# Reworked tail of the last MoE layer: final expert's down projection in plain fp32, merged with the closing RMS norm and the output writes

A Trainium2 kernel in Tile, reviewed for correctness before it was run.

## The reference

~~~python
import math
import jax, jax.numpy as jnp
from jax import lax
import numpy as np
D_MODEL = 1024
BATCH = 1
SEQ = 1024
DEPTH = 2
CTX_LEN = 256
GRID_W = 64
MIX_WIDTH = D_MODEL
ATTN_HEADS = 4
ATTN_QK_DIM = 64
ATTN_V_DIM = 2 * ATTN_QK_DIM
Q_W = ATTN_HEADS * 2 * ATTN_QK_DIM
ATTN_WIDTH = ATTN_HEADS * ATTN_V_DIM
CONV_WIDTH = MIX_WIDTH - ATTN_WIDTH
CONV_GROUPS = 8
CONV_K = 3
K_OFF = Q_W
V_OFF = 2 * Q_W
B_OFF = V_OFF + ATTN_WIDTH
C_OFF = B_OFF + CONV_WIDTH
X_OFF = C_OFF + CONV_WIDTH
EVEN_IN = X_OFF + CONV_WIDTH
CHUNK = 128
CMLP_GROUPS = 4
CMLP_WIDTH = MIX_WIDTH
N_EXPERTS = 16
EXPERT_HIDDEN = D_MODEL
CAPACITY_FACTOR = 2
ROPE_THETA = 10000.0
NORM_EPS = 1e-6
Q_BLOCK = 128
N_EVEN = (DEPTH + 1) // 2
N_ODD = DEPTH // 2
kernel_name = "hybrid_diffattn_shortconv_chunkmlp_ecmoe_dit"
def _rms(x, g):
    xf = x.astype(jnp.float32)
    y = xf * lax.rsqrt(jnp.mean(xf * xf, axis=-1, keepdims=True) + NORM_EPS)
    return y.astype(x.dtype) * g
def _modulate(h, shift, scale):
    return h * (1 + scale) + shift
def _ctx_needed_after(l):
    return any(j % 2 == 0 for j in range(l + 1, DEPTH))
def _axial_rope_tables(n):
    rows = n // GRID_W
    row = jnp.repeat(jnp.arange(rows), GRID_W).astype(jnp.float32)
    col = jnp.tile(jnp.arange(GRID_W), rows).astype(jnp.float32)
    half = ATTN_QK_DIM // 2
    inv = 1.0 / (ROPE_THETA ** (jnp.arange(0, half, 2, dtype=jnp.float32) / half))
    ang_r = row[:, None] * inv
    ang_c = col[:, None] * inv
    ang = jnp.concatenate([ang_r, ang_r, ang_c, ang_c], axis=-1)
    return jnp.cos(ang), jnp.sin(ang)
def _apply_rope(x, cos, sin):
    quarter = ATTN_QK_DIM // 4
    xs = x.reshape(x.shape[:-1] + (2, 2, quarter))
    rot = jnp.stack([-xs[..., 1, :], xs[..., 0, :]], axis=-2).reshape(x.shape)
    cb = cos[None, :, None, None, :]
    sb = sin[None, :, None, None, :]
    return (x.astype(jnp.float32) * cb + rot.astype(jnp.float32) * sb).astype(x.dtype)
def _diff_attention(q, k, v, lam):
    bsz, n, heads, _, d = q.shape
    nb = n // Q_BLOCK
    qb = q.reshape(bsz, nb, Q_BLOCK, heads, 2, d).transpose(1, 0, 3, 4, 2, 5)
    kt = k.transpose(0, 2, 3, 1, 4)
    vt = v.transpose(0, 2, 1, 3)
    scale = d ** -0.5
    def one_block(q_blk):
        s = jnp.einsum('bhmqd,bhmkd->bhmqk', q_blk, kt).astype(jnp.float32) * scale
        p = jax.nn.softmax(s, axis=-1)
        a = p[:, :, 0] - lam * p[:, :, 1]
        return jnp.einsum('bhqk,bhkv->bhqv', a.astype(vt.dtype), vt)
    o = lax.map(one_block, qb)
    return o.transpose(1, 0, 3, 2, 4).reshape(bsz, n, heads, -1)
def _short_conv(u, w):
    n = u.shape[1]
    pad = CONV_K // 2
    up = jnp.pad(u, ((0, 0), (pad, pad), (0, 0)))
    return sum(up[:, i:i + n] * w[i] for i in range(CONV_K))
def _diff_heads(qp, kp, vp, lam, subln, lam_init, cos=None, sin=None, k_prefix=None, v_prefix=None):
    bsz, n, _ = qp.shape
    q = qp.reshape(bsz, n, ATTN_HEADS, 2, ATTN_QK_DIM)
    k = kp.reshape(bsz, kp.shape[1], ATTN_HEADS, 2, ATTN_QK_DIM)
    v = vp.reshape(bsz, vp.shape[1], ATTN_HEADS, ATTN_V_DIM)
    if cos is not None:
        q = _apply_rope(q, cos, sin)
        k = _apply_rope(k, cos, sin)
    if k_prefix is not None:
        k = jnp.concatenate([k_prefix, k], axis=1)
        v = jnp.concatenate([v_prefix, v], axis=1)
    o = _diff_attention(q, k, v, lam)
    o = _rms(o, subln) * (1.0 - lam_init)
    return o.reshape(bsz, n, ATTN_WIDTH)
def _even_mixer(h, hc, w_in, lam_p, subln, conv_w, cos, sin, lam_init, ctx_out):
    bsz, m = hc.shape[0], hc.shape[1]
    lam = (jnp.exp(jnp.sum(lam_p[0] * lam_p[1]).astype(jnp.float32))
           - jnp.exp(jnp.sum(lam_p[2] * lam_p[3]).astype(jnp.float32)) + lam_init)
    p = h @ w_in
    q, k, v, gb, gc, xs = jnp.split(p, [K_OFF, V_OFF, B_OFF, C_OFF, X_OFF], axis=-1)
    if ctx_out:
        pc = hc @ w_in
        qc, kc, vc, gbc, gcc, xsc = jnp.split(pc, [K_OFF, V_OFF, B_OFF, C_OFF, X_OFF], axis=-1)
    else:
        kvc = hc @ w_in[:, K_OFF:B_OFF]
        kc, vc = jnp.split(kvc, [V_OFF - K_OFF], axis=-1)
    kc_h = kc.reshape(bsz, m, ATTN_HEADS, 2, ATTN_QK_DIM)
    vc_h = vc.reshape(bsz, m, ATTN_HEADS, ATTN_V_DIM)
    attn = _diff_heads(q, k, v, lam, subln, lam_init, cos, sin, kc_h, vc_h)
    conv = gb * _short_conv(gc * xs, conv_w)
    mix = jnp.concatenate([attn, conv], axis=-1)
    mix_c = None
    if ctx_out:
        attn_c = _diff_heads(qc, kc, vc, lam, subln, lam_init)
        conv_c = gbc * _short_conv(gcc * xsc, conv_w)
        mix_c = jnp.concatenate([attn_c, conv_c], axis=-1)
    return mix, mix_c
def _chunk_mlp(h, w_in, v_norm, w_s, b_s):
    bsz, n, _ = h.shape
    p = jax.nn.gelu(h @ w_in, approximate=False)
    u, v = jnp.split(p, 2, axis=-1)
    v = _rms(v, v_norm)
    gw = CMLP_WIDTH // CMLP_GROUPS
    vc = v.reshape(bsz, n // CHUNK, CHUNK, CMLP_GROUPS, gw)
    s = jnp.einsum('gij,bcjgw->bcigw', w_s, vc) + b_s.T[None, None, :, :, None]
    return u * s.reshape(bsz, n, CMLP_WIDTH)
def _expert_choice_moe(h, w_r, w_gate, w_up, w_down):
    bsz, n, d = h.shape
    cap = CAPACITY_FACTOR * n // N_EXPERTS
    probs = jax.nn.softmax((h @ w_r).astype(jnp.float32), axis=-1)
    vals, idx = lax.top_k(jnp.swapaxes(probs, 1, 2), cap)
    xs = jax.vmap(lambda hb, ib: hb[ib])(h, idx)
    a = jnp.einsum('becd,edf->becf', xs, w_gate)
    b = jnp.einsum('becd,edf->becf', xs, w_up)
    y = jnp.einsum('becf,efd->becd', jax.nn.silu(a) * b, w_down) * vals[..., None].astype(h.dtype)
    return jax.vmap(lambda yb, ib: jnp.zeros((n, d), yb.dtype).at[ib.reshape(-1)].add(yb.reshape(-1, d)))(y, idx)
def setup_inputs(seed: int = 0) -> dict:
    key = jax.random.key(seed)
    ks = jax.random.split(key, 24)
    nrm = lambda k, shape, s: jax.random.normal(k, shape, jnp.float32) * s
    D = D_MODEL
    return {
        "x": nrm(ks[0], (BATCH, SEQ, D), 1.0),
        "c": nrm(ks[1], (BATCH, D), 1.0),
        "ctx": nrm(ks[2], (BATCH, CTX_LEN, D), 1.0),
        "c_ctx": nrm(ks[3], (D,), 1.0),
        "w_mod": nrm(ks[4], (DEPTH, D, 6 * D), 0.5 * D ** -0.5),
        "b_mod": nrm(ks[5], (DEPTH, 6 * D), 0.02),
        "norm1": 1.0 + nrm(ks[6], (DEPTH, D), 0.02),
        "norm2": 1.0 + nrm(ks[7], (DEPTH, D), 0.02),
        "even_w_in": nrm(ks[8], (N_EVEN, D, EVEN_IN), D ** -0.5),
        "even_lambda": nrm(ks[9], (N_EVEN, 4, ATTN_QK_DIM), 0.1),
        "even_subln": 1.0 + nrm(ks[10], (N_EVEN, ATTN_V_DIM), 0.02),
        "even_conv_w": nrm(ks[11], (N_EVEN, CONV_K, CONV_WIDTH), CONV_K ** -0.5),
        "odd_w_in": nrm(ks[12], (N_ODD, D, 2 * CMLP_WIDTH), D ** -0.5),
        "odd_v_norm": 1.0 + nrm(ks[13], (N_ODD, CMLP_WIDTH), 0.02),
        "odd_w_s": nrm(ks[14], (N_ODD, CMLP_GROUPS, CHUNK, CHUNK), CHUNK ** -0.5),
        "odd_b_s": 1.0 + nrm(ks[15], (N_ODD, CMLP_GROUPS, CHUNK), 0.01),
        "w_out": nrm(ks[16], (DEPTH, MIX_WIDTH, D), MIX_WIDTH ** -0.5),
        "w_router": nrm(ks[17], (DEPTH, D, N_EXPERTS), D ** -0.5),
        "w_gate": nrm(ks[18], (DEPTH, N_EXPERTS, D, EXPERT_HIDDEN), D ** -0.5),
        "w_up": nrm(ks[19], (DEPTH, N_EXPERTS, D, EXPERT_HIDDEN), D ** -0.5),
        "w_down": nrm(ks[20], (DEPTH, N_EXPERTS, EXPERT_HIDDEN, D), EXPERT_HIDDEN ** -0.5),
        "final_norm": 1.0 + nrm(ks[21], (D,), 0.02),
    }
def reference(x, c, ctx, c_ctx, w_mod, b_mod, norm1, norm2, even_w_in, even_lambda, even_subln,
              even_conv_w, odd_w_in, odd_v_norm, odd_w_s, odd_b_s, w_out, w_router, w_gate, w_up,
              w_down, final_norm):
    n_lat = x.shape[1]
    cos, sin = _axial_rope_tables(n_lat)
    xc = ctx
    sc_c = jax.nn.silu(c)
    sc_ctx = jax.nn.silu(c_ctx)
    for l in range(DEPTH):
        ctx_out = _ctx_needed_after(l)
        need_c = (l % 2 == 0) or ctx_out
        mod = sc_c @ w_mod[l] + b_mod[l]
        sh1, scl1, g1, sh2, scl2, g2 = jnp.split(mod[:, None, :], 6, axis=-1)
        h = _modulate(_rms(x, norm1[l]), sh1, scl1)
        if need_c:
            modc = sc_ctx @ w_mod[l] + b_mod[l]
            csh1, cscl1, cg1, csh2, cscl2, cg2 = jnp.split(modc, 6)
            hc = _modulate(_rms(xc, norm1[l]), csh1, cscl1)
        if l % 2 == 0:
            e = l // 2
            lam_init = 0.8 - 0.6 * math.exp(-0.3 * l)
            mix, mix_c = _even_mixer(h, hc, even_w_in[e], even_lambda[e], even_subln[e],
                                     even_conv_w[e], cos, sin, lam_init, ctx_out)
        else:
            o = l // 2
            mix = _chunk_mlp(h, odd_w_in[o], odd_v_norm[o], odd_w_s[o], odd_b_s[o])
            mix_c = _chunk_mlp(hc, odd_w_in[o], odd_v_norm[o], odd_w_s[o], odd_b_s[o]) if ctx_out else None
        x = x + g1 * (mix @ w_out[l])
        h2 = _modulate(_rms(x, norm2[l]), sh2, scl2)
        x = x + g2 * _expert_choice_moe(h2, w_router[l], w_gate[l], w_up[l], w_down[l])
        if ctx_out:
            xc = xc + cg1 * (mix_c @ w_out[l])
            hc2 = _modulate(_rms(xc, norm2[l]), csh2, cscl2)
            xc = xc + cg2 * _expert_choice_moe(hc2, w_router[l], w_gate[l], w_up[l], w_down[l])
    return _rms(x, final_norm)
_first_inputs = setup_inputs
def setup_inputs(seed=0):
    import zlib
    import numpy as np
    out = dict(_first_inputs(seed))
    spreads = {}
    factors = {'norm1': 4.277,
     'norm2': 6.365,
     'even_lambda': 8.0,
     'even_subln': 8.0,
     'odd_v_norm': 8.0,
     'odd_b_s': 8.0,
     'final_norm': 2.751}
    for name, (base, spread) in spreads.items():
        noise = np.random.default_rng([zlib.crc32(name.encode()), seed]).standard_normal(out[name].shape)
        drawn = base * np.exp(spread * noise) if base else spread * noise
        out[name] = __import__('jax').numpy.asarray(drawn.astype(out[name].dtype))
    for name, factor in factors.items():
        out[name] = (out[name] * factor).astype(out[name].dtype)
    return out
_drawn_inputs = setup_inputs
def setup_inputs(seed=0):
    import zlib
    import numpy as np
    out = dict(_drawn_inputs(seed))
    spreads = {}
    factors = {'even_subln': 20.885,
     'odd_v_norm': 156.166,
     'odd_b_s': 200.0,
     'final_norm': 21.797,
     'norm2': 4.083}
    for name, (base, spread) in spreads.items():
        noise = np.random.default_rng([zlib.crc32(name.encode()), seed]).standard_normal(out[name].shape)
        drawn = base * np.exp(spread * noise) if base else spread * noise
        out[name] = __import__('jax').numpy.asarray(drawn.astype(out[name].dtype))
    for name, factor in factors.items():
        out[name] = (out[name] * factor).astype(out[name].dtype)
    return out
~~~

## The kernel before

This version passed the check below.

Parts that the change does not touch are left out, as marked.

~~~python
from contextlib import ExitStack, nullcontext
import concourse.bass as bass
import concourse.tile as tile
from concourse import mybir
F32 = mybir.dt.float32
F32R = mybir.dt.float32r
BF = mybir.dt.bfloat16
I32 = mybir.dt.int32
AF = mybir.ActivationFunctionType
OP = mybir.AluOpType
AX = mybir.AxisListType
PSUM = bass.MemoryType.PSUM
DRAM = bass.MemoryType.DRAM
P = 128
D = 1024
KC = 8
SEQ = 1024
NT = 8
CTX = 256
NCT = 2
HEADS = 4
NE = 16
CAP = 128
EPS = 1e-6
ARENA = 52 * 1024 - 64
SHAPES = {
    "sizes": (D, SEQ, CTX),
}
AHEAD = 4
LASTP = 6
ADDS = 3, 6
GROUPS = {3: (0, 4), 5: (4, 2), 6: (6, 1), 7: (7, 1)}
HOLD = 36, 36
SYNC = mybir.DependencyInfo(mybir.DependencyClass.Sync, mybir.DependencyReason.DATA)
# ... lines 35 to 43 left out
class Arena:
    def __init__(self, nc, ctx, words):
        self.nc = nc
        self.base = (nc.sbuf_base + 63) // 64 * 64
        ctx.enter_context(nc.sbuf_tensor("arena", [P, words], F32))
# ... lines 49 to 51 left out
        self.zone = {}
    def _find(self, words, lo, hi, at=False, pack=False):
        grid = min(words & -words, 1024)
        best = None
# ... lines 56 to 68 left out
    def words(shape, dt):
# ... lines 70 to 72 left out
        return n, ((n if dt != BF else (n + 1) // 2) + 15) // 16 * 16
    def _zone(self, words, zone, pack=False):
        z = self.zone[zone]
        found = [self._find(words, lo, hi, pack=pack) for lo, hi in (z if isinstance(z[0], tuple) else (z,))]
        return min((f for f in found if f is not None), default=None)
    def room(self, shape, zone):
        return self._zone(self.words(shape, F32)[1], zone) is not None
    def alloc(self, shape, dt=F32, zone="work", at=None, pack=False):
        n, words = self.words(shape, dt)
        if zone == "work" and words <= 64:
            zone = "tiny"
        if at is not None:
            best = self._find(words, at, at + words, True)
        else:
            best = self._zone(words, zone, pack or zone in ("raw", "rows"))
        if best is None:
            raise RuntimeError(f"no room for {words} in {zone} {at} {self.zone.get(zone)}: {self.segs}")
        off = best[1]
# ... lines 91 to 102 left out
    def _take(self, off, words):
        out = []
        for s, n, t in self.segs:
            e = s + n
            if e <= off or s >= off + words:
                out.append([s, n, t])
                continue
            if s < off:
                out.append([s, off - s, t])
            if e > off + words:
                out.append([off + words, e - off - words, t])
        self.segs = out
    def release(self, off, words):
        self.clock += 1
        self.segs.append([off, words, self.clock])
        self.segs.sort()
class Net:
    def __init__(self, tc, ctx, a, out, manual=False):
# ... lines 121 to 123 left out
        ps = ctx.enter_context(tc.tile_pool(name="ps", bufs=1, space=PSUM))
        dr = ctx.enter_context(tc.tile_pool(name="dr", bufs=1, space=DRAM))
        self.A = Arena(self.nc, ctx, ARENA)
        self.PS = ps.tile([P, 8, 512], F32, name="psum")
        self.X = dr.tile([SEQ, D], F32, name="xbuf")
        self.H2 = dr.tile([SEQ, D], F32, name="h2buf")
        self.QD = dr.tile([NT, P, HEADS, 4, P], F32, name="qbuf")
        self.MD = dr.tile([NT, P, KC, 2, P], F32, name="mixbuf")
        self.MR = dr.tile([2, 6, D], F32, name="modrows")
        self.dbg = {}
    def bank(self, b, n=1):
        return self.PS[:, b:b + n, :].rearrange("p a b -> p (a b)")
    def split(self, hi, lo, src, eng=None):
        copy = self.nc.scalar.copy(hi, src)
        return copy, (eng or self.nc.vector).tensor_tensor(out=lo, in0=src, in1=hi.bitcast(F32), op=OP.subtract)
    def queued(self, *behind):
        with ExitStack() as stack:
            for i in behind:
                stack.enter_context(self.tc.issue_after(i.ins))
            return stack.pop_all()
    def bcast_load(self, dst, src_row, n):
        self.nc.sync.dma_start(dst, bass.AP(tensor=src_row.tensor, offset=src_row.offset,
                                            ap=[[0, P], [1, n]]))
    def rsqrt(self, *pairs):
        nc, A = self.nc, self.A
        w = A.alloc([2 * len(pairs)])
        rows = [(*p, *(w[:, 2 * j + i:2 * j + i + 1] for i in range(2))) if len(p) == 2 else p
                for j, p in enumerate(pairs)]
        for d, s, v, t in rows:
            nc.vector.tensor_scalar(v, s, 0.5 / D, 0.5 * EPS, op0=OP.mult, op1=OP.add)
        for d, s, v, t in rows:
            nc.vector.tensor_scalar(d.bitcast(I32), v.bitcast(I32), -0.5, float(0x5F3759DF - 0x400000),
                                    op0=OP.mult, op1=OP.add)
        for _ in range(3):
            for d, s, v, t in rows:
                if d.shape[-1] > 1:
                    nc.vector.tensor_tensor(out=t, in0=d, in1=v, op=OP.mult)
                    nc.vector.tensor_tensor(out=t, in0=t, in1=d, op=OP.mult)
                else:
                    nc.vector.scalar_tensor_tensor(t, d, v, d, op0=OP.mult, op1=OP.mult)
            for d, s, v, t in rows:
                nc.vector.scalar_tensor_tensor(d, t, 1.5, d, op0=OP.subtract, op1=OP.mult, reverse0=True)
        w.free()
    def constants(self):
        nc, A, a = self.nc, self.A, self.a
        self.ident = A.alloc([P], zone="const")
        ij = A.alloc([P])
        nc.gpsimd.iota(ij.ap.bitcast(I32), pattern=[[1, P]], base=0, channel_multiplier=-1)
        nc.vector.tensor_scalar(self.ident.ap, ij.ap.bitcast(I32), 0.0, None, op0=OP.is_equal)
        self.upto = A.alloc([P], BF, zone="const")
        nc.vector.tensor_scalar(self.upto.ap, ij.ap.bitcast(I32), 0.0, None, op0=OP.is_ge)
        ij.free()
        self.ones = A.alloc([P], BF, zone="const")
        nc.vector.memset(self.ones.ap, 1.0)
        self.onec = A.alloc([1], zone="const")
        nc.vector.memset(self.onec.ap, 1.0)
        self.iota = A.alloc([P], BF, zone="const")
        nc.gpsimd.iota(self.iota.ap, pattern=[[1, P]], base=1, channel_multiplier=0,
                       allow_small_or_imprecise_dtypes=True)
        self.part = A.alloc([1], zone="const")
        nc.gpsimd.iota(self.part.ap, pattern=[[0, 1]], base=0, channel_multiplier=1,
                       allow_small_or_imprecise_dtypes=True)
        rows = A.alloc([P])
        nc.vector.memset(rows.ap, 0.0)
        def put(r, n, ap):
            nc.sync.dma_start(rows[r:r + n, :], ap)
        put(0, 8, a["c"].rearrange("o (k p) -> (o k) p", p=P))
        put(8, 8, a["c_ctx"].rearrange("(k p) -> k p", p=P))
        put(16, 16, a["norm1"].rearrange("l (k p) -> (l k) p", p=P))
        put(32, 12, a["even_conv_w"].rearrange("o i (k p) -> (o i k) p", p=P))
        put(44, 1, a["even_subln"])
        for l in range(2):
            put(48 + 16 * l, 16, a["b_mod"][l, 0:2 * D].rearrange("(k p) -> k p", p=P))
        pt = self.bank(7)[:, :P]
        nc.tensor.transpose(pt, rows.ap, self.ident.ap)
        self.cols = A.alloc([P], zone="const")
        nc.scalar.copy(self.cols.ap, pt)
        rows.free()
        self.sc = A.alloc([2, KC], zone="const")
        nc.scalar.activation(self.sc.ap, self.cols[:, 0:16].rearrange("p (s k) -> p s k", s=2), AF.Silu)
        self.subln = A.alloc([1], zone="const")
        nc.vector.tensor_scalar(self.subln.ap, self.cols[:, 44:45], 1.0 - 0.2, None, op0=OP.mult)
        lam = A.alloc([4, 64])
        self.bcast_load(lam.ap, a["even_lambda"], 256)
        pr = A.alloc([2, 64])
        v = lam.ap.rearrange("p (a b) n -> p a b n", a=2)
        nc.vector.tensor_tensor(out=pr.ap, in0=v[:, :, 0], in1=v[:, :, 1], op=OP.mult)
        s2 = A.alloc([2])
        nc.vector.tensor_reduce(out=s2.ap, in_=pr.ap, axis=AX.X, op=OP.add)
        e2 = A.alloc([2])
        nc.scalar.activation(e2.ap, s2.ap, AF.Exp)
        self.neglam = A.alloc([1], zone="const")
        nc.vector.tensor_tensor(out=self.neglam.ap, in0=e2[:, 1:2], in1=e2[:, 0:1], op=OP.subtract)
        nc.vector.tensor_scalar(self.neglam.ap, self.neglam.ap, -0.2, None, op0=OP.add)
        for b in (lam, pr, s2, e2):
            b.free()
    def first_mods(self):
        nc, A, a = self.nc, self.A, self.a
        rows = self.PS[0:2, 4:6, :]
        acc = A.alloc([2, D])
        for k in range(KC):
            w = A.alloc([2 * D], zone="big")
            nc.sync.dma_start(w.ap, a["w_mod"][0, k * P:(k + 1) * P, 0:2 * D])
            for j in range(2):
                nc.tensor.matmul(rows[:, j, :], self.sc[:, :, k], w[:, j * 512:(j + 1) * 512],
                                 start=(k == 0), stop=(k == KC - 1))
            for i in range(2):
                if k == 0:
                    nc.vector.tensor_scalar(acc[:, i], w[:, D:], self.sc[:, i, k:k + 1], None, op0=OP.mult)
                else:
                    nc.vector.scalar_tensor_tensor(acc[:, i], w[:, D:], self.sc[:, i, k:k + 1], acc[:, i],
                                                   op0=OP.mult, op1=OP.add)
            w.free()
        pc = self.bank(3)[:, :32].rearrange("p (s j) -> p s j", s=2)
        for i in range(2):
            for j in range(8):
                nc.tensor.matmul(pc[:, i, 8 + j:9 + j], acc[:, i, j * P:(j + 1) * P], self.onec.ap,
                                 start=True, stop=True)
        acc.free()
        for j in range(2):
            row = A.alloc([512])
            if j % 2:
                nc.scalar.copy(row[0:2, :], rows[:, j, :])
            else:
                nc.vector.tensor_copy(row[0:2, :], rows[:, j, :])
            for i in range(4):
                nc.tensor.transpose(pc[:, :, 4 * j + i], row[0:2, i * P:(i + 1) * P], self.ident[0:2, 0:2])
            row.free()
        self.shift, self.scale = A.alloc([2, KC], zone="const"), A.alloc([2, KC], zone="const")
        both = lambda c: self.cols[:, None, c:c + 8].to_broadcast([P, 2, KC])
        nc.vector.tensor_tensor(out=self.shift.ap, in0=pc[:, :, 0:8], in1=both(48), op=OP.add)
        m = A.alloc([2, KC])
        nc.vector.tensor_tensor(out=m.ap, in0=pc[:, :, 8:16], in1=both(56), op=OP.add)
        nc.vector.scalar_tensor_tensor(self.scale.ap, m.ap, 1.0, both(16), op0=OP.add, op1=OP.mult)
        m.free()
    def late_mods(self, passes):
# ... lines 260 to 271 left out
        for i, (l, c0, k, c) in enumerate(steps):
# ... lines 273 to 302 left out
            acc.free()
    def xn_tile(self, src, dst, banks):
        nc, A = self.nc, self.A
        x = A.alloc([D])
# ... lines 307 to 350 left out
    def conv(self, cc, w):
# ... lines 352 to 369 left out
        for _, _, hi, lo in w.values():
            hi.free()
            lo.free()
    def rope(self, dst, src, blk, scale):
        nc, A = self.nc, self.A
        r = slice(blk * 512, (blk + 1) * 512)
# ... lines 376 to 512 left out
    def attention(self):
        nc, A, a = self.nc, self.A, self.a
        NK = SEQ + CTX
# ... lines 516 to 533 left out
        KB = ((0, 512), (512, 512), (1024, 256))
# ... lines 535 to 541 left out
        def scores(u, m):
# ... lines 543 to 549 left out
            S = self.bank(3 * m, 3)
# ... lines 551 to 565 left out
        def combine(u):
# ... lines 567 to 573 left out
            sm.free()
        def turn(u, last):
            p = pp[u]
            if not last:
# ... lines 578 to 716 left out
    def project(self, l, w, spare, late):
# ... lines 718 to 726 left out
        for t in range(NT):
# ... lines 728 to 789 left out
            nc.gpsimd.dma_start(self.X[t * P:(t + 1) * P, :], x.ap)
            def scaled():
                with self.tc.issue_after(probs.ins) if t in GROUPS else nullcontext():
                    nc.vector.scalar_tensor_tensor(h2.ap, x.ap, st[:, 4:5], a2.ap, op0=OP.mult, op1=OP.mult)
            def shifted(first=None):
                add = nc.gpsimd.tensor_tensor(out=h2.ap, in0=h2.ap, in1=sh2.ap, op=OP.add)
                if first:
                    self.tc.add_manual_dep(add.ins, first.ins.name, SYNC, reason="alone with the sort")
# ... lines 798 to 839 left out
    def bitonic(self, lanes, x):
# ... lines 841 to 851 left out
        return x
    def lanes(self, src, first, n):
        nc, A = self.nc, self.A
        up = A.alloc([P], zone="sort")
# ... lines 856 to 898 left out
    def route(self):
# ... lines 900 to 922 left out
        self.slot = A.alloc([NT, NE], BF, zone="const")
        nc.vector.tensor_tensor(out=self.slot.ap, in0=w[:, 0], in1=w[:, 1], op=OP.add)
        for b in (w, ge, over):
            b.free()
    def start_stream(self, l, hold):
        nc, A, a = self.nc, self.A, self.a
        order = [(0, "w_gate"), (0, "w_up")]
        for e in range(NE - 1):
            order += [(e + 1, "w_gate"), (e, "w_down"), (e + 1, "w_up")]
        order[-2:] = order[:-3:-1]
        order.append((NE - 1, "w_down"))
        stream = [(e, m, i) for e, m in order for i in range(KC)]
        self.raws = raws = {}
        loads = []
        self.hold, self.after, self.extra = hold, [], iter(())
        def pump(most=99):
            if not stream and A.room([D], "ring"):
                next(self.extra, None)
            for _ in range(most):
                if not (stream and A.room([D], "ring")) or len(loads) == self.hold:
                    break
                e, m, k = stream.pop(0)
                raw = A.alloc([D], zone="ring")
                load = nc.sync.dma_start(raw.ap, a[m][l, e, k * P:(k + 1) * P, :])
                loads.append(load.ins)
                for before in loads[-1 - AHEAD:-AHEAD] + self.after:
                    self.tc.add_manual_dep(load.ins, before.name, SYNC, reason="few loads under way")
                self.after = []
                raws[e, m, k] = raw
        self.pump = pump
    def moe(self, l, tail, at):
        nc, A, a = self.nc, self.A, self.a
        XT_AT, H_AT, XG_AT, G2_AT = at
        pump, raws = self.pump, self.raws
        G, XT, H = {}, {}, {}
        def prep(e):
            oh = A.alloc([NT, P], BF, at=XG_AT)
            nc.vector.tensor_tensor(out=oh.ap, in0=self.iota[:, None, :].to_broadcast([P, NT, P]),
                                    in1=self.slot[:, :, e:e + 1].to_broadcast([P, NT, P]), op=OP.is_equal)
            pi = self.bank(7)[:, :5]
            for t in range(NT):
                nc.tensor.matmul(pi, oh[:, t, :], self.aux[:, t, e, 0:5], start=(t == 0), stop=(t == NT - 1))
            oh.free()
            val, idx = A.alloc([1]), A.alloc([1])
            nc.vector.tensor_scalar(idx.ap.bitcast(I32), pi[:, 0:1], pi[:, 1:2], None, op0=OP.add)
            last = nc.vector.tensor_reduce(out=val.ap, in_=pi[:, 2:5], axis=AX.X, op=OP.add)
            xg = A.alloc([D], at=XG_AT)
            gather = nc.gpsimd.indirect_dma_start(out=xg.ap, out_offset=None, in_=self.H2,
                                         in_offset=bass.IndirectOffsetOnAxis(ap=idx.ap.bitcast(I32)[:, :1], axis=0))
            G[e] = (xg, val, idx)
            return last, gather
        def to_psum(src, g):
            b = self.bank(6 + g).rearrange("p (j n) -> p j n", n=P)
            for j in range(4):
                k = 4 * g + j
                nc.tensor.transpose(b[:, j, :], src[:, k * P:(k + 1) * P], self.ident.ap)
            return b
        def half(b, at):
# ... lines 981 to 983 left out
        def product(e, m, x, banks, mid=None):
            for k in range(KC):
                pump()
                raw, hi = raws.pop((e, m, k)), A.alloc([D], F32R, zone="big")
                lo = raw.alias([D], F32R)
                self.converted = self.split(hi.ap, lo, raw.ap)
                xh, xl = x[k // 4]
                for st, wt, first, last in ((xh, hi.ap, k == 0, False), (xl, hi.ap, False, False),
                                            (xh, lo, False, k == KC - 1)):
                    for n in range(2):
                        mm = nc.tensor.matmul(self.bank(banks + n), st[:, k % 4], wt[:, n * 512:(n + 1) * 512],
                                              start=first, stop=last)
                hi.free()
                raw.free()
                if k % 4 == 3:
                    for b in x[k // 4]:
                        if m != "w_gate":
                            b.free()
                    if mid:
                        with self.tc.issue_after(mm.ins):
                            mid(k // 4)
        def gate(e, mid=None):
            product(e, "w_gate", XT[e], 4, mid)
        def silu(e):
            H[e] = A.alloc([D], at=XG_AT)
            nc.scalar.activation(H[e].ap, self.bank(4, 2), AF.Silu)
        def up(e, mid=None):
            product(e, "w_up", XT[e], 2, mid)
            s = H[e]
            nc.vector.scalar_tensor_tensor(s.ap, s.ap, G[e][1].ap, self.bank(2, 2), op0=OP.mult, op1=OP.mult)
            del XT[e]
        def turn(e, g):
            if g == 0:
                src, at = H[e], XT_AT if e == NE - 1 else H_AT
                H[e] = [half(to_psum(src.ap, i), at + 1024 * i) for i in range(2)]
                src.free()
            elif e + 2 < NE:
                prep(e + 2)
        def down(e, mid=None):
            product(e, "w_down", H.pop(e), 0, mid)
            xg, val, idx = G.pop(e)
            if l == 1 and e == NE - 1:
                self.final(g2)
                return
            y = A.alloc([D], at=H_AT)
            if l == 1 and e == NE - 2:
                nc.vector.tensor_tensor(out=y.ap, in0=self.bank(0, 2), in1=g2.ap, op=OP.mult)
                self.y = y
                return
            if e == NE - 1:
                self.last_rows(y, g2)
            else:
                nc.scalar.copy(y.ap, self.bank(0, 2))
                nc.gpsimd.tensor_tensor(out=y.ap, in0=y.ap, in1=g2.ap, op=OP.mult)
            nc.gpsimd.indirect_dma_start(out=self.X,
                                         out_offset=bass.IndirectOffsetOnAxis(ap=idx.ap.bitcast(I32)[:, :1], axis=0),
                                         in_=y.ap, in_offset=None, compute_op=OP.add)
            for b in (y, val, idx):
                b.free()
        def cols(e, g):
            if g == 0:
                XT[e] = [to_psum(G[e][0].ap, i) for i in range(2)]
                G[e][0].free()
            XT[e][g] = half(XT[e][g], XT_AT + 1024 * g)
            if g and e == 0:
                prep(1)
            elif g == 0 and e:
                silu(e - 1)
        pump()
        last, gather = prep(0)
        self.hold, self.after = None, [gather.ins]
        pump()
        tail.__exit__(None, None, None)
        g2 = A.alloc([D], at=G2_AT)
        self.bcast_load(g2.ap, self.MR[l, 3], D)
        with self.tc.issue_after(last.ins), self.tc.issue_after(self.exp.ins):
            cols(0, 0)
            cols(0, 1)
            gate(0)
            for e in range(NE):
                if l == 1 and e == NE - 2:
                    self.extra = self.final_steps([G[e][2] for e in (NE - 2, NE - 1)])
                if e + 1 < NE:
                    up(e, lambda g, e=e: cols(e + 1, g))
                    gate(e + 1, lambda g, e=e: turn(e, g))
                elif l == 0:
                    self.mix_start(G[e][2])
                if e + 2 == NE:
# ... lines 1072 to 1074 left out
                else:
                    down(e)
        for b in (g2, self.slot, self.aux, self.probs):
            b.free()
    def placing(self, place, tok, idx):
        nc, A = self.nc, self.A
        f = A.alloc([1])
        nc.gpsimd.iota(tok.ap, pattern=[[1, tok.words]], base=0, channel_multiplier=0,
                       allow_small_or_imprecise_dtypes=True)
        nc.vector.tensor_copy(f.ap, idx.ap.bitcast(I32))
        nc.vector.tensor_scalar(place.ap, tok.ap, f.ap, None, op0=OP.is_equal)
        tok.free()
        f.free()
    def mix_start(self, idx):
        A = self.A
        A.zone["h"] = (16384, 32768)
        self.place = A.alloc([2 * P], F32R, zone="h")
        self.placing(self.place, A.alloc([2 * P], zone="h"), idx)
        self.xs = [A.alloc([D], zone="h") for _ in range(2)]
        for t, x in enumerate(self.xs):
            self.nc.sync.dma_start(x.ap, self.X[t * P:(t + 1) * P, :])
    def last_rows(self, y, g2):
        nc, A = self.nc, self.A
        self.last = hi, lo = A.alloc([D], F32R, zone="h"), A.alloc([D], F32R, zone="h")
        for n in range(2):
            r = slice(n * 512, (n + 1) * 512)
            nc.vector.tensor_tensor(out=y[:, r], in0=self.bank(n), in1=g2[:, r], op=OP.mult)
            self.split(hi[:, r], lo[:, r], y[:, r])
    def layer1_mix(self):
        nc, A, a = self.nc, self.A, self.a
        A.zone["h"], A.zone["work"] = (16384, 32768), ((8192, 16384), (49152, 51200))
        blocks = []
        def block(src, c0, gate=None):
            lo, hi = ((0, 4096), (40960, 45056))[len(blocks) % 2]
            raw, hi = A.alloc([KC, 512], at=lo), A.alloc([KC, 512], F32R, at=hi)
            lo = raw.alias([KC, 512], F32R)
            for i in range(4):
                nc.sync.dma_start(raw[:, 2 * i:2 * i + 2], src.rearrange("(k p) n -> p k n", p=P)
                                  [:, 2 * i:2 * i + 2, c0:c0 + 512])
            for k in range(KC):
                if gate:
                    nc.vector.tensor_tensor(out=raw[:, k], in0=raw[:, k], in1=gate[:, c0:c0 + 512], op=OP.mult)
                self.split(hi[:, k], lo[:, k], raw[:, k], None if blocks or k % 2 else nc.gpsimd)
            blocks.append((hi, lo, hi, raw))
            return blocks[-1]
        win = a["odd_w_in"][0]
        w = block(win, D)
        sh, sc = A.alloc([D], at=49152), A.alloc([D], at=50176)
        for i, b in ((4, sh), (5, sc)):
            self.bcast_load(b.ap, self.MR[1, i], D)
        hs = []
        for t, x in enumerate(self.xs):
# ... lines 1127 to 1178 left out
        V = A.alloc([NT, D], at=32768)
        def tok(t, w, b):
            wh, wl = w[:2]
            hh, hl = hs[t]
            for k in range(KC):
                nc.tensor.matmul(b, hl[:, k], wh[:, k, :], start=(k == 0), stop=False)
                nc.tensor.matmul(b, hh[:, k], wl[:, k, :], start=False, stop=False)
                nc.tensor.matmul(b, hh[:, k], wh[:, k, :], start=False, stop=(k == KC - 1))
        def spatial(t, vh, vl):
            o = self.bank(4, 2)
            for g in range(4):
                r = slice(g * 256, (g + 1) * 256)
                nc.tensor.matmul(o[:, r], wsT[:, 1, g], vh[:, r], start=True, stop=False)
                nc.tensor.matmul(o[:, r], wsT[:, 0, g], vl[:, r], start=False, stop=False)
                nc.tensor.matmul(o[:, r], wsT[:, 0, g], vh[:, r], start=False, stop=True)
                nc.scalar.activation(V[:, t, r], o[:, r], AF.Identity, bias=bsT[:, g:g + 1])
            vh.free()
# ... lines 1196 to 1198 left out
        for half in range(2):
            wn = None
            for t in range(NT):
# ... lines 1202 to 1207 left out
                tok(t, w, b)
                r = slice(half * 512, (half + 1) * 512)
                nc.scalar.activation(V[:, t, r], b, AF.Gelu)
                if half == 1:
                    if prev is not None:
                        spatial(*prev)
                    sq, st = A.alloc([D]), A.alloc([2])
                    nc.scalar.activation(sq.ap, V[:, t], AF.Square, accum_out=st[:, 0:1])
                    self.rsqrt((st[:, 1:2], st[:, 0:1]))
                    nc.vector.scalar_tensor_tensor(sq.ap, V[:, t], st[:, 1:2], vn.ap, op0=OP.mult, op1=OP.mult)
                    vh, vl = A.alloc([D], F32R), A.alloc([D], F32R)
# ... lines 1219 to 1230 left out
        def turn(t):
            b = self.bank(4, 2).rearrange("p (k n) -> p k n", k=KC)
            for k in range(KC):
                nc.tensor.transpose(b[:, k, :], V[:, t, k * P:(k + 1) * P], self.ident.ap)
            self.split(hs[t][0].ap, hs[t][1].ap, b)
        prev2 = None
        for half in range(2):
# ... lines 1238 to 1240 left out
                for x in (vn, wsT, bsT):
                    x.free()
                mods = self.late_mods(((1, 2 * D), (1, 4 * D)))
            else:
                g1 = self.load_g1(1)
                wo.append(block(a["w_out"][1], 0, g1))
            for t in range(NT):
                b = self.bank(n % 4)
                n += 1
                tok(t, w, b)
                r = slice(half * 512, (half + 1) * 512)
                u = A.alloc([512])
                nc.scalar.activation(u.ap, b, AF.Gelu)
                nc.vector.tensor_tensor(out=V[:, t, r], in0=V[:, t, r], in1=u.ap, op=OP.mult)
                u.free()
                for _ in range(3):
                    next(mods, None)
                if half == 1:
                    if prev2 is not None:
                        turn(prev2)
                    prev2 = t
            for x in w[2:]:
                x.free()
            w = wn
        turn(prev2)
        V.free()
        wo.append(block(a["w_out"][1], 512, g1))
        g1.free()
        self.router_weights(1)
        return hs, wo
    def final_steps(self, ids):
        nc, A, a = self.nc, self.A, self.a
        self.ids, self.xs, self.xg = ids, [], []
        for t in range(NT):
            x = A.alloc([D], zone="ring")
            nc.sync.dma_start(x.ap, self.X[t * P:(t + 1) * P, :])
            self.xs.append(x)
            yield
        for idx in ids:
            x = A.alloc([D], zone="ring")
            nc.gpsimd.indirect_dma_start(out=x.ap, out_offset=None, in_=self.X,
                                         in_offset=bass.IndirectOffsetOnAxis(ap=idx.ap.bitcast(I32)[:, :1], axis=0))
            self.xg.append(x)
            yield
        self.fn = A.alloc([D], zone="ring")
        self.bcast_load(self.fn.ap, a["final_norm"], D)
        yield
        junk = A.alloc([D], zone="ring")
        yield
        self.both = A.alloc([P], zone="ring")
        f = A.alloc([2])
        for i, idx in enumerate(ids):
            nc.vector.tensor_copy(f[:, i:i + 1], idx.ap.bitcast(I32))
        self.numbers = f
        yield
        w = A.alloc([4, NT])
        ss, v, z, self.rs = (w[:, i] for i in range(4))
        for t, x in enumerate(self.xs):
            yield
            nc.scalar.activation(junk.ap, x.ap, AF.Square, accum_out=ss[:, t:t + 1])
        junk.free()
        yield
        self.rsqrt((self.rs, ss, v, z))
    def final(self, g2):
        nc, A = self.nc, self.A
        for _ in self.extra:
            pass
        behind = self.converted[1]
        def rows(tiles):
            nonlocal behind
            for t in tiles:
                x = self.xs[t]
                with self.queued(behind):
                    behind = nc.vector.scalar_tensor_tensor(x.ap, x.ap, self.rs[:, t:t + 1], self.fn.ap,
                                                            op0=OP.mult, op1=OP.mult)
                nc.sync.dma_start(self.out[0, t * P:(t + 1) * P, :], x.ap)
        rows(range(5))
        y = A.alloc([D], zone="ring")
        for n in range(2):
            r = slice(n * 512, (n + 1) * 512)
            with self.queued(behind):
                behind = nc.vector.tensor_tensor(out=y[:, r], in0=self.bank(n), in1=g2[:, r], op=OP.mult)
        rows(range(5, NT))
        pb = self.bank(2)[:, :P]
        nc.tensor.matmul(pb, self.numbers[:, 1:2].to_broadcast([P, P]), self.ident.ap, start=True, stop=True)
        nc.vector.tensor_scalar(self.both.ap, pb, self.numbers[:, 0:1], None, op0=OP.is_equal)
        srcs = [self.bank(6, 2), self.bank(4, 2)]
        for i, parts in ((1, ((self.ident, self.xg[1]), (self.both, self.y), (self.ident, y))),
                         (0, ((self.ident, self.xg[0]), (self.ident, self.y)))):
            for part in parts:
                for n in range(2):
                    r = slice(n * 512, (n + 1) * 512)
                    nc.tensor.matmul(srcs[i][:, r], part[0].ap, part[1][:, r], start=part is parts[0],
                                     stop=part is parts[-1])
        w = A.alloc([4, 2])
        ss, v, z, rs = (w[:, i] for i in range(4))
        outs = [A.alloc([D], zone="ring") for _ in range(2)]
        for i in (1, 0):
            nc.scalar.activation(outs[i].ap, srcs[i], AF.Square, accum_out=ss[:, i:i + 1])
        self.rsqrt((rs, ss, v, z))
        for i, o in enumerate(outs):
            nc.vector.scalar_tensor_tensor(o.ap, srcs[i], rs[:, i:i + 1], self.fn.ap, op0=OP.mult, op1=OP.mult)
            nc.gpsimd.indirect_dma_start(out=self.out[0],
                                         out_offset=bass.IndirectOffsetOnAxis(ap=self.ids[i].ap.bitcast(I32)[:, :1], axis=0),
                                         in_=o.ap, in_offset=None)
    def run(self):
        nc, A, a = self.nc, self.A, self.a
        A.zone.update(const=(51200, 52736), tiny=(52736, ARENA), work=(38400, 49152))
        self.constants()
        self.layer0_mix()
        def mix0(t):
            m = A.alloc([KC, 2, P], F32R, zone="m")
            nc.sync.dma_start(m.ap.bitcast(F32), self.MD[t])
            return m[:, :, 0], m[:, :, 1], m.free
        self.prefetch(mix0, lambda t: a["x"][0, t * P:(t + 1) * P, :])
        self.router_weights(0)
        w = self.attention()
        self.start_stream(0, HOLD[0])
        tail = self.project(0, w, ((30720, 34816),), ((0, 10240), (15360, 20480), (24576, 36864),
                                                     (38912, 40960), (40960, 45056), (49152, 51200)))
        A.zone["big"] = (37888, 38912), (45056, 49152)
        A.zone["ring"] += ((20480, 24576),)
        self.moe(0, tail, (10240, 12288, 14336, 36864))
        hs, w = self.layer1_mix()
        def mix1(t):
            h, l = hs[t]
            return h, l, lambda: (h.free(), l.free())
        A.zone["rows"], A.zone["work"] = (33792, 35840), (8192, 11264)
        A.zone["ring"] = (14336, 15360), (16384, 32768), (35840, 40960)
        A.zone["hT"], A.zone["sort"] = (11264, 13312), (49152, 51200)
        A.zone["x"] = (13312, 14336), (15360, 16384)
        self.start_stream(1, HOLD[1])
        self.prefetch(mix1, lambda t: self.X[t * P:(t + 1) * P, :])
        tail = self.project(1, w, (), ((0, 8192), (16384, 32768), (32768, 36864), (36864, 40960),
                                   (40960, 47104), (14336, 15360)))
        A.zone["big"] = (15360, 16384), (47104, 51200)
        self.moe(1, tail, (8192, 10240, 12288, 13312))
_INS = ["x", "c", "ctx", "c_ctx", "w_mod", "b_mod", "norm1", "norm2", "even_w_in", "even_lambda", "even_subln",
        "even_conv_w", "odd_w_in", "odd_v_norm", "odd_w_s", "odd_b_s", "w_out", "w_router", "w_gate", "w_up",
        "w_down", "final_norm"]
def _rope_tables():
    import numpy as np
# ... lines 1383 to 1385 left out
    ang_c = (pos % 64).astype(np.float32)[:, None] * inv
    ang = np.concatenate([ang_r, ang_r, ang_c, ang_c], axis=-1)
    sign = np.where((np.arange(64) % 32) < 16, -1.0, 1.0).astype(np.float32)
    cos = np.cos(ang.astype(np.float64)).astype(np.float32)
    sin = np.sin(ang.astype(np.float64)).astype(np.float32) * sign
    two = lambda z: np.ascontiguousarray(np.concatenate([z, z], axis=1).T)
    return two(cos), two(sin)
def kernel(**inputs):
    import numpy as np
    import concourse.bacc as bacc
    from concourse.bass_utils import run_bass_kernel_spmd
    nc = bacc.Bacc("TRN2", target_bir_lowering=False, num_devices=1)
    cos, sin = _rope_tables()
    arrays = {name: np.ascontiguousarray(inputs[name]) for name in _INS}
    arrays["rope_cos"], arrays["rope_sin"] = cos, sin
    args, feed = {}, {}
    for name, v in arrays.items():
        args[name] = nc.dram_tensor(f"in_{name}_dram", v.shape, mybir.dt.from_np(v.dtype), kind="ExternalInput").ap()
        feed[f"in_{name}_dram"] = v
    out = nc.dram_tensor("out_0_dram", (1, SEQ, D), F32, kind="ExternalOutput").ap()
    with tile.TileContext(nc) as tc:
        with ExitStack() as ctx:
            Net(tc, ctx, args, out).run()
    r = run_bass_kernel_spmd(nc, [feed], core_ids=[0])
    return r.results[0]["out_0_dram"]
~~~

## The change

The tail should do less work after the last weights arrive. Expert 15's down projection skips the hi/lo split and runs as fp32 matmuls straight from the loaded weight tiles. Expert 14's contribution to shared tokens is added inside the same PSUM accumulation through the `both` selection matrix. Residual rows are added on the vector engine instead of through identity matmuls. Squares, rsqrt factors, scaling and stores are chained in two groups per engine, so most rows are written while the last expert is still being multiplied.

~~~diff
--- before.py
+++ after.py
@@ -161,10 +161,11 @@
                     nc.vector.tensor_tensor(out=t, in0=t, in1=d, op=OP.mult)
                 else:
                     nc.vector.scalar_tensor_tensor(t, d, v, d, op0=OP.mult, op1=OP.mult)
             for d, s, v, t in rows:
-                nc.vector.scalar_tensor_tensor(d, t, 1.5, d, op0=OP.subtract, op1=OP.mult, reverse0=True)
+                done = nc.vector.scalar_tensor_tensor(d, t, 1.5, d, op0=OP.subtract, op1=OP.mult, reverse0=True)
         w.free()
+        return done
     def constants(self):
         nc, A, a = self.nc, self.A, self.a
         self.ident = A.alloc([P], zone="const")
         ij = A.alloc([P])
@@ -1014,23 +1015,27 @@
             del XT[e]
         def turn(e, g):
             if g == 0:
                 src, at = H[e], XT_AT if e == NE - 1 else H_AT
+                if l == 1 and e == NE - 1:
+                    H[e] = A.alloc([KC, P], at=at)
+                    for i in range(2):
+                        nc.scalar.copy(H[e][:, 4 * i:4 * i + 4], to_psum(src.ap, i))
+                    src.free()
+                    return
                 H[e] = [half(to_psum(src.ap, i), at + 1024 * i) for i in range(2)]
                 src.free()
             elif e + 2 < NE:
                 prep(e + 2)
         def down(e, mid=None):
+            if l == 1 and e == NE - 1:
+                self.final(H.pop(e), [raws.pop((e, "w_down", k)) for k in range(KC)], g2)
+                return
             product(e, "w_down", H.pop(e), 0, mid)
             xg, val, idx = G.pop(e)
-            if l == 1 and e == NE - 1:
-                self.final(g2)
+            if l == 1 and e == NE - 2:
                 return
             y = A.alloc([D], at=H_AT)
-            if l == 1 and e == NE - 2:
-                nc.vector.tensor_tensor(out=y.ap, in0=self.bank(0, 2), in1=g2.ap, op=OP.mult)
-                self.y = y
-                return
             if e == NE - 1:
                 self.last_rows(y, g2)
             else:
                 nc.scalar.copy(y.ap, self.bank(0, 2))
@@ -1270,80 +1275,82 @@
         return hs, wo
     def final_steps(self, ids):
         nc, A, a = self.nc, self.A, self.a
         self.ids, self.xs, self.xg = ids, [], []
-        for t in range(NT):
-            x = A.alloc([D], zone="ring")
-            nc.sync.dma_start(x.ap, self.X[t * P:(t + 1) * P, :])
-            self.xs.append(x)
+        self.fn = A.alloc([D], zone="ring")
+        self.bcast_load(self.fn.ap, a["final_norm"], D)
+        for i, idx in enumerate(ids):
+            for t in range(4 * i, 4 * i + 4):
+                yield
+                x = A.alloc([D], zone="ring")
+                nc.sync.dma_start(x.ap, self.X[t * P:(t + 1) * P, :])
+                self.xs.append(x)
             yield
-        for idx in ids:
             x = A.alloc([D], zone="ring")
             nc.gpsimd.indirect_dma_start(out=x.ap, out_offset=None, in_=self.X,
                                          in_offset=bass.IndirectOffsetOnAxis(ap=idx.ap.bitcast(I32)[:, :1], axis=0))
             self.xg.append(x)
-            yield
-        self.fn = A.alloc([D], zone="ring")
-        self.bcast_load(self.fn.ap, a["final_norm"], D)
-        yield
-        junk = A.alloc([D], zone="ring")
-        yield
-        self.both = A.alloc([P], zone="ring")
-        f = A.alloc([2])
-        for i, idx in enumerate(ids):
-            nc.vector.tensor_copy(f[:, i:i + 1], idx.ap.bitcast(I32))
-        self.numbers = f
-        yield
-        w = A.alloc([4, NT])
-        ss, v, z, self.rs = (w[:, i] for i in range(4))
-        for t, x in enumerate(self.xs):
-            yield
-            nc.scalar.activation(junk.ap, x.ap, AF.Square, accum_out=ss[:, t:t + 1])
-        junk.free()
-        yield
-        self.rsqrt((self.rs, ss, v, z))
-    def final(self, g2):
+    def final(self, h, w_down, g2):
         nc, A = self.nc, self.A
         for _ in self.extra:
             pass
-        behind = self.converted[1]
-        def rows(tiles):
-            nonlocal behind
-            for t in tiles:
-                x = self.xs[t]
-                with self.queued(behind):
-                    behind = nc.vector.scalar_tensor_tensor(x.ap, x.ap, self.rs[:, t:t + 1], self.fn.ap,
-                                                            op0=OP.mult, op1=OP.mult)
+        both, f, w = A.alloc([P], zone="ring"), A.alloc([2]), A.alloc([4, NT + 2])
+        junk, y, raw, last = (A.alloc([D], zone="ring") for _ in range(4))
+        ss, v, z, rs = (w[:, i] for i in range(4))
+        copy, low = self.converted
+        order = {"act": copy, "dve": low}
+        def then(engine, f, *args, **kw):
+            with self.queued(order[engine]):
+                order[engine] = f(*args, **kw)
+        def square(src, i):
+            then("act", nc.scalar.activation, junk.ap, src, AF.Square, accum_out=ss[:, i:i + 1])
+        def factors(a, b):
+            with self.queued(order["dve"]):
+                order["dve"] = self.rsqrt(tuple(m[:, a:b] for m in (rs, ss, v, z)))
+        def scaled(x, i, t=None):
+            then("dve", nc.vector.scalar_tensor_tensor, x.ap, x.ap, rs[:, i:i + 1], self.fn.ap, op0=OP.mult, op1=OP.mult)
+            if t is None:
+                nc.gpsimd.indirect_dma_start(out=self.out[0], out_offset=bass.IndirectOffsetOnAxis(
+                    ap=self.ids[i - NT].ap.bitcast(I32)[:, :1], axis=0), in_=x.ap, in_offset=None)
+            else:
                 nc.sync.dma_start(self.out[0, t * P:(t + 1) * P, :], x.ap)
-        rows(range(5))
-        y = A.alloc([D], zone="ring")
+        for i, idx in enumerate(self.ids):
+            nc.vector.tensor_copy(f[:, i:i + 1], idx.ap.bitcast(I32))
+        pb = self.bank(2)[:, :P]
+        for k in range(KC):
+            for n in range(2):
+                r = slice(n * 512, (n + 1) * 512)
+                mm = nc.tensor.matmul(self.bank(4 + n), h[:, k], w_down[k][:, r], start=k == 0, stop=k == KC - 1)
+            if k == 0:
+                nc.tensor.matmul(pb, f[:, 1:2].to_broadcast([P, P]), self.ident.ap, start=True, stop=True)
+                nc.vector.tensor_scalar(both.ap, pb, f[:, 0:1], None, op0=OP.is_equal)
+            elif k == KC - 2:
+                with self.queued(mm):
+                    for n in range(2):
+                        r = slice(n * 512, (n + 1) * 512)
+                        nc.tensor.matmul(self.bank(4 + n), both.ap, raw[:, r], start=False, stop=False)
+        for t in range(4):
+            square(self.xs[t].ap, t)
+        factors(0, 4)
+        for t in range(4):
+            scaled(self.xs[t], t, t)
+        then("act", nc.scalar.copy, raw.ap, self.bank(0, 2))
+        then("dve", nc.vector.tensor_tensor, out=y.ap, in0=self.bank(0, 2), in1=g2.ap, op=OP.mult)
+        then("dve", nc.vector.tensor_tensor, out=y.ap, in0=y.ap, in1=self.xg[0].ap, op=OP.add)
+        for t in range(4, NT):
+            square(self.xs[t].ap, t)
+        square(y.ap, NT)
+        factors(4, NT + 1)
+        for t in range(4, NT):
+            scaled(self.xs[t], t, t)
+        scaled(y, NT)
         for n in range(2):
             r = slice(n * 512, (n + 1) * 512)
-            with self.queued(behind):
-                behind = nc.vector.tensor_tensor(out=y[:, r], in0=self.bank(n), in1=g2[:, r], op=OP.mult)
-        rows(range(5, NT))
-        pb = self.bank(2)[:, :P]
-        nc.tensor.matmul(pb, self.numbers[:, 1:2].to_broadcast([P, P]), self.ident.ap, start=True, stop=True)
-        nc.vector.tensor_scalar(self.both.ap, pb, self.numbers[:, 0:1], None, op0=OP.is_equal)
-        srcs = [self.bank(6, 2), self.bank(4, 2)]
-        for i, parts in ((1, ((self.ident, self.xg[1]), (self.both, self.y), (self.ident, y))),
-                         (0, ((self.ident, self.xg[0]), (self.ident, self.y)))):
-            for part in parts:
-                for n in range(2):
-                    r = slice(n * 512, (n + 1) * 512)
-                    nc.tensor.matmul(srcs[i][:, r], part[0].ap, part[1][:, r], start=part is parts[0],
-                                     stop=part is parts[-1])
-        w = A.alloc([4, 2])
-        ss, v, z, rs = (w[:, i] for i in range(4))
-        outs = [A.alloc([D], zone="ring") for _ in range(2)]
-        for i in (1, 0):
-            nc.scalar.activation(outs[i].ap, srcs[i], AF.Square, accum_out=ss[:, i:i + 1])
-        self.rsqrt((rs, ss, v, z))
-        for i, o in enumerate(outs):
-            nc.vector.scalar_tensor_tensor(o.ap, srcs[i], rs[:, i:i + 1], self.fn.ap, op0=OP.mult, op1=OP.mult)
-            nc.gpsimd.indirect_dma_start(out=self.out[0],
-                                         out_offset=bass.IndirectOffsetOnAxis(ap=self.ids[i].ap.bitcast(I32)[:, :1], axis=0),
-                                         in_=o.ap, in_offset=None)
+            then("dve", nc.vector.tensor_tensor, out=last[:, r], in0=self.bank(4 + n), in1=g2[:, r], op=OP.mult)
+        then("dve", nc.vector.tensor_tensor, out=last.ap, in0=last.ap, in1=self.xg[1].ap, op=OP.add)
+        square(last.ap, NT + 1)
+        factors(NT + 1, NT + 2)
+        scaled(last, NT + 1)
     def run(self):
         nc, A, a = self.nc, self.A, self.a
         A.zone.update(const=(51200, 52736), tiny=(52736, ARENA), work=(38400, 49152))
         self.constants()
~~~

## The check

The check is the build for the chip, then a run in the instruction-level simulator with its race detector on. The run must end, and the outputs must be finite and agree with the reference within bounds. The ways it can end:

A. it passes
B. a data race: two accesses to the same memory (SBUF, PSUM or DRAM) that nothing orders, a PSUM bank conflict among them
C. a semaphore race: a wait that different increments can meet, or an increment or clear that is not ordered with a wait and can change what the wait sees
D. deadlock or hang: instructions wait on each other for ever, whether the build finds the cycle, the simulator stops, or the run times out
E. NaN or inf turns up in an output or on the way
F. wrong values: finite, but they differ from the reference by more than the check allows
G. a read of memory that was never written or still holds another tile's data, or an access out of bounds
H. the build refuses the kernel: no space, an operand or instruction that the hardware rules do not allow, or a check of the builder such as low-precision accumulation
I. the chip stops the program with an error

## The review, before the run

**Least trusted: `raw` in `final`.** It is one of four fresh ring buffers: `junk, y, raw, last = (A.alloc([D], zone="ring") for _ in range(4))`.

- Its only writer is `then("act", nc.scalar.copy, raw.ap, self.bank(0, 2))`, placed after the first four squares, `factors(0, 4)` and four `scaled` calls.
- Its only readers are `nc.tensor.matmul(self.bank(4 + n), both.ap, raw[:, r], start=False, stop=False)`, inside the weight loop at `k == KC - 2`. That loop stands above the copy.

Tile derives dependencies from the order in which instructions are traced. The two matmuls therefore see no write of `raw`, and the later copy gets a write-after-read edge behind them. `self.queued(mm)` only places them behind the k=6 matmul on the PE; it does not tie them to the copy. The matmuls always run on the slot's previous contents.

The ring appears to have 39 slots of 1024 words (0–8192, 16384–47104, 14336–15360). At `final`, 8 hold w_down and 11 hold `fn`, `xs` and `xg`. `raw` takes a recycled slot whose last write was a weight's low part, `lo = raw.alias([D], F32R)`.

If the simulator tracks ownership of the arena's buffers, it refuses this read. If it does not, the stale values are finite and tiny, so tokens chosen by both experts lose expert 14's term. `both` is nonzero only for those tokens, so a few rows would be off by several percent.

**No cycle or race from this.** The matmuls need only `h`, `w_down`, `both` and stale `raw`. The copy waits for them, and every `queued` edge points backward in the trace. The mistake is deterministic.

**Loads of the last w_down.** 384 loads against 39 slots means the stream empties at step 345. `extra` is set at step 344, before `up(14)`. From step 346 each pump advances it once; its 11 allocations finish near step 356, before `down(14)` ends at 375. All eight `raws.pop` keys exist. `for _ in self.extra` drains any remainder.

**X reads.** `down(13)` is traced before `extra` is created, so every scatter-add for experts 0–13 precedes the X loads and gathers.

**`H[15]`.** It takes 1024 words at `XT_AT`, where the old code took 2048 in the same call. `src` is freed after both copies are traced. Safe.

**PSUM.**
- Banks 4 and 5 were read by `silu(15)` before `start=k == 0`. Each bank holds one group: k=0–6, the selection term, then k=7 with `stop`.
- The `pb` matmul starts a group in bank 2. The Trainium skill's PSUM page limits a start's clearing to that bank and the quadrants written, so banks 4 and 5 are undisturbed.
- Banks 0 and 1 are read by ACT and then DVE; Tile orders same-bank accesses.

**Operands and room.** fp32 matmuls with 512 columns already exist in `first_mods`. `both[p, q]` compares idx0[p] with idx1[q], the right orientation for lhsT. `w` is 40 words (48 padded), within the tiny zone. `rsqrt` handles widths 4, 5 and 1, and now returns its last DVE instruction.

**Algebra, if `raw` were written in time.** `last = g2 * (y15 + both.T @ y14) + xg[1]` and `y = g2 * y14 + xg[0]`. Both match the old result, and `val` is already inside `H`.

**Output order.** All eight row stores are traced before the scatter for ids[0], and ids[1] comes last. Shared tokens therefore keep the row meant to include both experts.

**NaN.** The recycled slot held finite weight residue, so NaN is unlikely.

Chances: A 4%, B 3%, C 1%, D 2%, E 2%, F 38%, G 47%, H 3%, I 0%.

Forecast: G.

## The result

The version read memory that it had not written, or went out of bounds.

~~~text
RuntimeError: Attempt to read data for sbuf tensor buf3720_19576 (id: 3726) accessed memory that's potentially conflicting with
  - buf3680_19388 (line 97, 
~~~

## The repair

A later version passed the same check. Against the failing version:

~~~diff
--- before.py
+++ after.py
@@ -1309,39 +1309,39 @@
         def scaled(x, i, t=None):
             then("dve", nc.vector.scalar_tensor_tensor, x.ap, x.ap, rs[:, i:i + 1], self.fn.ap, op0=OP.mult, op1=OP.mult)
             if t is None:
                 nc.gpsimd.indirect_dma_start(out=self.out[0], out_offset=bass.IndirectOffsetOnAxis(
                     ap=self.ids[i - NT].ap.bitcast(I32)[:, :1], axis=0), in_=x.ap, in_offset=None)
             else:
                 nc.sync.dma_start(self.out[0, t * P:(t + 1) * P, :], x.ap)
         for i, idx in enumerate(self.ids):
             nc.vector.tensor_copy(f[:, i:i + 1], idx.ap.bitcast(I32))
+        for t in range(4):
+            square(self.xs[t].ap, t)
+        factors(0, 4)
+        for t in range(4):
+            scaled(self.xs[t], t, t)
+        then("act", nc.scalar.copy, raw.ap, self.bank(0, 2))
+        then("dve", nc.vector.tensor_tensor, out=y.ap, in0=self.bank(0, 2), in1=g2.ap, op=OP.mult)
+        then("dve", nc.vector.tensor_tensor, out=y.ap, in0=y.ap, in1=self.xg[0].ap, op=OP.add)
         pb = self.bank(2)[:, :P]
         for k in range(KC):
             for n in range(2):
                 r = slice(n * 512, (n + 1) * 512)
                 mm = nc.tensor.matmul(self.bank(4 + n), h[:, k], w_down[k][:, r], start=k == 0, stop=k == KC - 1)
             if k == 0:
                 nc.tensor.matmul(pb, f[:, 1:2].to_broadcast([P, P]), self.ident.ap, start=True, stop=True)
                 nc.vector.tensor_scalar(both.ap, pb, f[:, 0:1], None, op0=OP.is_equal)
             elif k == KC - 2:
                 with self.queued(mm):
                     for n in range(2):
                         r = slice(n * 512, (n + 1) * 512)
                         nc.tensor.matmul(self.bank(4 + n), both.ap, raw[:, r], start=False, stop=False)
-        for t in range(4):
-            square(self.xs[t].ap, t)
-        factors(0, 4)
-        for t in range(4):
-            scaled(self.xs[t], t, t)
-        then("act", nc.scalar.copy, raw.ap, self.bank(0, 2))
-        then("dve", nc.vector.tensor_tensor, out=y.ap, in0=self.bank(0, 2), in1=g2.ap, op=OP.mult)
-        then("dve", nc.vector.tensor_tensor, out=y.ap, in0=y.ap, in1=self.xg[0].ap, op=OP.add)
         for t in range(4, NT):
             square(self.xs[t].ap, t)
         square(y.ap, NT)
         factors(4, NT + 1)
         for t in range(4, NT):
             scaled(self.xs[t], t, t)
         scaled(y, NT)
         for n in range(2):
             r = slice(n * 512, (n + 1) * 512)
~~~

## Which parts matter

Each of these was run through the same check:

- only the part of the repair at lines 1318 to 1318 (from `pb = self.bank(2)[:, :P]`) of the failing version: passed the check
- only the part of the repair at lines 1331 to 1338 (from `for t in range(4):`) of the failing version: read memory that it had not written, or went out of bounds, as before

## Why

**The fault.** In `final`, `raw` is a fresh ring buffer: `junk, y, raw, last = (A.alloc([D], zone="ring") for _ in range(4))`. Nothing writes it before it is read.

Its readers are the two matmuls under `elif k == KC - 2:`, namely `nc.tensor.matmul(self.bank(4 + n), both.ap, raw[:, r], start=False, stop=False)`. Its only writer is `then("act", nc.scalar.copy, raw.ap, self.bank(0, 2))`, which stands below the whole `for k in range(KC)` loop.

**How the message comes about.** Tile takes dependencies from the order in which instructions are traced. When the matmuls are traced, `raw` has no writer, so they get no edge to the copy. The copy, traced later, must wait behind them as a write after a read. `with self.queued(mm):` ties the matmuls to an earlier matmul, not to the copy. So the read always precedes the write.

The ring is recycled, so the bytes still belong to an earlier buffer. The simulator refuses such a read, as it reports: "Attempt to read data for sbuf tensor buf3720_19576 (id: 3726) accessed memory that's potentially conflicting with" an earlier buffer, `buf3680_19388`.

**The repair.** It moves one block (squares 0–3, `factors(0, 4)`, four `scaled` calls, the copy into `raw`, the two writes of `y`) from below the loop to above `pb = self.bank(2)[:, :P]`. Inserting the block at 1318 alone passed. Deleting it at 1331–1338 alone failed as before: `raw` then has no writer at all, and `y` has none before it is first read. The insertion is therefore what removes the refusal.

Within the block, the copy into `raw` is the line that matters. No other buffer's first read and first write change order: `y`, `last` and `both` were already written before they were read, and `junk` is only written. With the copy first, the matmuls get a true read-after-write edge. That cures the fault; it does not merely silence the check. Moving that one copy line alone above the loop should be enough (not run).

**The deletion is still needed for correct values.** With the insertion alone, the block runs twice. `raw` and `y` are recomputed to the same values, which is harmless. The tiles `xs[0]` to `xs[3]`, however, are scaled in place, squared, and scaled by `self.fn` again. By the algebra this replaces a row's `final_norm` factor by roughly its square over its mean. `final_norm` spreads by 2% around its base, so elements shift by about 2%. That variant passed, so the check did not object to a deviation of that size on up to half the rows.

**Not settled.** The message is cut off and names neither the reading instruction nor what `buf3680_19388` held. The allocator's body is left out, so the buffer numbers cannot be mapped to `raw` directly. The identification rests on the code and on the two part runs.

## On a chip

Going by the code, it would do harm: the matmuls would multiply whatever the slot held before, so tokens chosen by both of the last two experts would get stale data in place of expert 14's term. Where `both` is zero, finite stale data adds nothing. No chip run is shown.

## The review in hindsight

The review was right, both on the line and on the letter. The deciding step was to set writer against reader in trace order: "That loop stands above the copy." From there it drew that the copy could only get a write-after-read edge, and that `self.queued(mm)` did not help.

It left the letter close, 47% against 38%, because it made the outcome hang on whether the simulator tracks ownership of the arena's buffers. The message, which names two buffers of the same style, shows that it does.

Two side statements remain unproved. The claim that the slot's last write was a weight's low part fits the printed code, but the cut-off message does not confirm it. "off by several percent" was not worked out, and the insertion-only run passed with a calculated shift of about 2% on up to half the rows, so F was not assured even if the stale read had been let through.

## What to carry to other kernels

When a change interleaves a late producer's result into an earlier loop, list each freshly allocated buffer and check that its first write is traced above its first read. In straight-line code, Tile's own tracking orders a read only behind writes already traced, and an ordering helper such as `issue_after` adds an edge to the instruction it is given, not to a producer traced later. After moving a block, check that the old copy is gone: a duplicated in-place scaling can still pass a tolerance check, as the insertion-only run did.
